# A change to a kernel

A Trainium2 kernel in raw Bass. Each change is traced through the code before it is run; then its result is given, and at the end why.

## The inputs

From the reference program:

~~~python
D_MODEL = 1024
BATCH = 1
SEQ = 512
DEPTH = 2
GRID_W = 64
CTX_LEN = 256
HEAD_DIM = 64
GQA_Q_HEADS = 8
GQA_KV_HEADS = 2
GQA_GROUP = GQA_Q_HEADS // GQA_KV_HEADS
DIFF_HEADS = 4
DIFF_V_DIM = 2 * HEAD_DIM
CONV_CH = 512
CONV_WIDTH = 31
D_FF = -(-8 * D_MODEL // (3 * 256)) * 256
Q_BLOCK = 128
ROPE_THETA = 10000.0
EPS = 1e-6
ATTN_SCALE = HEAD_DIM ** -0.5
GQA_Q_W = GQA_Q_HEADS * HEAD_DIM
GQA_KV_W = GQA_KV_HEADS * HEAD_DIM
DIFF_QK_W = DIFF_HEADS * 2 * HEAD_DIM
DIFF_V_W = DIFF_HEADS * DIFF_V_DIM
CONV_IN_W = 2 * CONV_CH
IN_WIDTHS = (GQA_Q_W, GQA_KV_W, GQA_KV_W, DIFF_QK_W, DIFF_QK_W, DIFF_V_W, CONV_IN_W)
D_IN = sum(IN_WIDTHS)
IN_OFFSETS = tuple(int(v) for v in np.cumsum(IN_WIDTHS)[:-1])
N_BRANCH = 3
kernel_name = "hybrid_gqa_diffattn_conformer_prefix_dit"
~~~

The reference program's inputs, by name, type and shape:

~~~text
x: float32 [1, 512, 1024]
c: float32 [1, 1024]
ctx: float32 [1, 256, 1024]
c_ctx: float32 [1024]
w_mod: float32 [2, 1024, 6144]
b_mod: float32 [2, 6144]
g_norm1: float32 [2, 1024]
w_in: float32 [2, 1024, 3328]
w_gate: float32 [2, 1024, 3072]
b_gate: float32 [2, 3072]
g_q_gqa: float32 [2, 64]
g_k_gqa: float32 [2, 64]
g_q_diff: float32 [2, 64]
g_k_diff: float32 [2, 64]
lambda_q1: float32 [2, 64]
lambda_k1: float32 [2, 64]
lambda_q2: float32 [2, 64]
lambda_k2: float32 [2, 64]
g_subln: float32 [2, 128]
w_dw: float32 [2, 31, 512]
b_dw: float32 [2, 512]
g_conv_ln: float32 [2, 512]
b_conv_ln: float32 [2, 512]
w_a: float32 [2, 512, 1024]
w_b: float32 [2, 512, 1024]
w_c: float32 [2, 512, 1024]
w_out: float32 [2, 1024, 1024]
g_norm2: float32 [2, 1024]
w_ffn_in: float32 [2, 1024, 5632]
w_ffn_out: float32 [2, 2816, 1024]
~~~

## The kernel

This version passes the check below. Parts that the changes do not touch are left out, as marked.

~~~python
from contextlib import ExitStack, contextmanager
import math
import numpy as np
import concourse.bass as bass
from concourse import mybir
F32 = mybir.dt.float32
F32R = mybir.dt.float32r
ALU = mybir.AluOpType
ACT = mybir.ActivationFunctionType
AX_X = mybir.AxisListType.X
P = 128
D = 1024
KC = D // P
DEPTH = 2
LAT, CTX = 512, 256
TOK = LAT + CTX
# ... lines 17 to 39 left out
GROUPS = [[(0, 4), (4, 4), (8, 4), (12, 4), (16, 4), (20, 2)], [(0, 8), (8, 8), (16, 6)]]
SLOTS, STAGES = 3, 2
OPS = ("A11", "S3", "A12", "S1", "S2", "A22", "S4")
# ... lines 43 to 45 left out
def plain(l, g):
    return 0 if l == 0 and g else GROUPS[l][g][1]
# ... lines 48 to 53 left out
MOD_GROUP = 256
MOD_GROUPS = 6 * D // MOD_GROUP
MOD_FIRST = 2 * D // MOD_GROUP
SH1, SC1, GT1, SH2, SC2, GT2 = range(6)
# ... lines 58 to 71 stand in the diff
V_BGATE = V_G + DEPTH * 2 * KC * 2
V_GQK = V_BGATE + DEPTH * 24
V_GSUB = V_GQK + DEPTH * 4
V_BDW = V_GSUB + DEPTH
# ... lines 76 to 81 left out
class Counts:
    def __init__(self, banks):
        self.n, self.loops, self.banks = {}, [], banks
    def at(self, name, off=0):
        v = self.n.get(name, 0) + off
        for i, per in self.loops:
            if per.get(name):
                v = i * per[name] + v
        return v
    def pair(self, name, off=0):
        return self.banks[name][self.n.get(name, 0) + off]
    def step(self, name, k=1):
        self.n[name] = self.n.get(name, 0) + k
# ... lines 95 to 114 left out
def weight_tiles(upto=None):
# ... lines 116 to 122 left out
        for g, (_, n) in enumerate(GROUPS[l]):
# ... lines 124 to 130 left out
        at = len(weight_tiles(l)) + len(merge_order(l)) + KC
        for g, (k0, n) in enumerate(GROUPS[l]):
# ... lines 133 to 148 left out
def build(nc, xT, vecs, consts, wdw, w_mod, w_in, w_gate, w_br, w_out, w_fi, w_fo, out):
    x_next = nc.dram_tensor("x_next", (P, KC, LAT), F32).ap()
    with ExitStack() as ctx:
        def sb(name, shape, dt):
            return ctx.enter_context(nc.sbuf_tensor(name, shape, dt))
        sems = {}
        def S(name):
            if name not in sems:
                sems[name] = ctx.enter_context(nc.semaphore("s_" + name))
            return sems[name]
# ... lines 159 to 170 left out
        X = sb("X", [P, KC, TOK], F32)
        M = sb("M", [P, KC * TOK], F32)
# ... lines 173 to 175 left out
        G = sb("G", [P, TOK], F32)
# ... lines 177 to 187 left out
        SC = sb("SC", [P, KC, 2], F32)
# ... lines 189 to 203 left out
        pairs = lambda t: t[:, 0:3 * P].rearrange("p (k m d) -> p k m d", k=3, m=2)
# ... lines 205 to 208 left out
        MM = M[:, 0:KC * TOK].rearrange("p (k t) -> p k t", k=KC)
# ... lines 210 to 225 left out
        SOON_RAW = [[soon(o) for o in (18, 20, 22)], [soon(o) for o in (0, 2, 4, 9)]]
        SOON_SUM = [[soon(6), soon(12)], [soon(15), soon(18)]]
        GV = [[M[:, D * o:D * (o + 1)] for o in at_] for at_ in ((1, 2), (1, 2), (1, 2), (1,), (2,), (1,), (2,))]
# ... lines 229 to 231 left out
        ps = lambda n, w: ctx.enter_context(nc.psum_tensor(n, [P, w], F32))
        acc = [ps("acc0", 512), ps("acc1", 512)]
        aux = [ps("aux0", 512), ps("aux1", 512)]
# ... lines 235 to 251 left out
        nr = lambda l: len(ranges(l, False))
# ... lines 253 to 258 left out
        def next_tiles(l, j):
            wide, slim = ranges(l, True), ranges(l, False)
# ... lines 261 to 277 left out
        def last_slots(l, j):
            return {name: s for s, ends in enumerate(slot_ends(l, j)) for name, _, last in ends if last}
        def glu_count(l, j):
            pieces = [len(stream_pieces(0, n_tok(k))) for k in range(DEPTH)]
            return 4 * sum(pieces[:l]) + max(0, j - 4) * pieces[l]
        def qk_count(l, j):
            return 13 * l + (2 + j if j < 4 else 5 + 2 * (j - 3))
        def squared(l, what, j, n):
            before = sum(len(ranges(k, w)) * (HEADS if not w else 5) for k in range(l) for w in (False, True))
# ... lines 287 to 291 left out
        def raws(l, kind, g, i):
            steps = raw_steps()
            done = sum(n for _, _, n in steps[:[v[:2] for v in steps].index((kind, (g, i)))])
            n = dict((v[:2], v[2]) for v in steps)[kind, (g, i)]
            return range(done, done + n) if l == 0 else range(0)
        def raw_steps():
# ... lines 298 to 313 stand in the diff
            return dict(tile=2, acc=2 * nr(l))
        def madds(l, b, j):
            return 1 + sum(2 * KC * nr(k) for k in range(l)) + ((b - 1) * KC + j + 1) * nr(l)
        def ahead_store(l, j, a, w):
            if l:
                return X[:, AHEAD[l].index(j), a:a + w]
            o = CC * XW + AHEAD[l].index(j) * n_tok(l) + a
            return X1[:, o:o + w]
        def ahead_all(l):
            if l:
                return X[:, 0:len(AHEAD[l]), 0:n_tok(l)]
            return X1[:, CC * XW:CC * XW + len(AHEAD[l]) * n_tok(l)]
# ... lines 326 to 331 stand in the diff
        def conv_halves(l):
            w = conv_width(l)
            return [(0, w // 2 + w % 2), (w // 2 + w % 2, w // 2)]
# ... lines 335 to 337 left out
        X1 = X[:, :, :].rearrange("p k t -> p (k t)")
        def XC(l, ch):
            if l:
                return X[:, 2 * ch:2 * ch + 2, LAT:TOK]
            return X1[:, ch * XW:ch * XW + conv_width(l)]
        def XC_half(l, ch, i):
            a, w = conv_halves(l)[i]
            return X[:, 2 * ch + i, LAT:TOK] if l else X1[:, ch * XW + a:ch * XW + a + w]
# ... lines 346 to 351 left out
        banks = {"acc": [], "aux": []}
        at = {}
# ... lines 354 to 406 left out
        def _(sp):
            c = Counts(banks)
            def tile(src, n):
# ... lines 410 to 412 left out
                for h, (a, w) in enumerate(halves(n)):
# ... lines 414 to 418 left out
                    sp.dma_start(STG[:, s, a:a + w], src[:, a:a + w]).then_inc(S(f"w_load{s}_{h}"), 16)
                c.step("tile")
            def raw(i):
                n, k = divmod(i, KC)
                l, part = LATER[n]
                g = l * MOD_GROUPS + part * 4
                if i == 0:
                    sp.wait_ge(S("t_ready"), 2)
                if i >= RAW_SLOTS:
                    sp.wait_ge(S("gv"), 2 * (i - RAW_SLOTS + 1))
                if i == KC + 1:
                    sp.wait_ge(S("t_ready"), 4)
                src = w_mod[g:g + 4, k // 4, :, k % 4 * MOD_GROUP:(k % 4 + 1) * MOD_GROUP].rearrange("g p c -> p g c")
                sp.dma_start(RAW(i).rearrange("p (g c) -> p g c", g=4), src).then_inc(S(f"raw{i % RAW_SLOTS}"), 16)
            def soon_raws(*tiles):
                for i in tiles:
# ... lines 435 to 440 left out
                    g = SOON[n] * 4
                    src = w_mod[g:g + 4, k // 4, :, k % 4 * MOD_GROUP:(k % 4 + 1) * MOD_GROUP].rearrange("g p c -> p g c")
                    sp.dma_start(SOON_RAW[n][k % slots].rearrange("p (g c) -> p g c", g=4), src).then_inc(S(f"soon{n}_{k % slots}"), 16)
# ... lines 444 to 447 left out
            def pair_load(p):
                l, g, f, _ = pair_list[p]
                before = [v for v in range(p) if turn_of(v) == turn_of(p)]
                for n in range(4):
# ... lines 452 to 454 left out
                        t = next(v for v in reversed(loads) if v < c.at("tile") and load_no[v] % STAGES == n // 2)
                        sp.wait_ge(S("w_split"), made(t, 1))
                    elif n == 0 and turn_of(p) and not before:
# ... lines 458 to 467 stand in the diff
            sp.dma_start(V[:, :], vecs[:, 0:V_LAM]).then_inc(S("vecs"), 16)
            sp.dma_start(LAMS, vecs[:, V_LAM:VECS]).then_inc(S("lams"), 16)
            sp.dma_start(K[:, K_ONES:CONSTS], consts[:, K_ONES:CONSTS]).then_inc(S("consts"), 16)
            for i in range(2):
                sp.dma_start(X[:, 4 * i:4 * i + 4, :], xT[:, 4 * i:4 * i + 4, :]).then_inc(S(f"x{i}"), 16)
# ... lines 473 to 478 left out
            for l in range(DEPTH):
                for t in [0, 2, 1, 3, *range(4, 10)][2 if l == 0 else 0:]:
                    tile(w_in[l, t], KC * P)
                    if l and t == 3:
                        sp.wait_ge(S("x_done"), l)
                        sp.dma_start(x_next, X[:, :, 0:LAT]).then_inc(S("saved"), 16)
# ... lines 485 to 491 left out
                for kind, b, j in merge_order(l):
# ... lines 493 to 499 left out
                    if l == 0 and kind == "branch" and b == 2:
                        soon_raws(*{1: (0, 1, 2), 6: (3, 4, 5), 7: (6, 7)}.get(j, ()))
                    if kind == "branch" and (b, j) == (2, KC - 1):
# ... lines 503 to 506 left out
                for j in c.repeat(sp, 4, per_out(l)):
                    for s in range(2):
                        tile(w_out[l, j * 2 + s], KC * P)
                        if l == 0:
                            soon_raws(*{3: (8, 9, 10, 11), 5: (12, 13), 6: (14, 15)}.get(j * 2 + s, ()))
                    ks = slice(2 * j, 2 * j + 2)
                    if l == 0:
                        sp.dma_start(X[:, ks, :], xT[:, ks, :]).then_inc(S(f"x_back{j}"), 16)
                    else:
                        sp.dma_start(X[:, ks, 0:LAT], x_next[:, ks, :]).then_inc(S(f"x_back{j}"), 16)
                for g, (k0, n) in enumerate(GROUPS[l]):
# ... lines 518 to 528 stand in the diff
                            lows_made(pairs[-2])
# ... lines 530 to 539 stand in the diff
                    sp.wait_ge(S("s_add"), 4 * len(pair_list))
                    sp.dma_start(K[:, 0:K_ONES], consts[:, 0:K_ONES]).then_inc(S("angles"), 16)
            for j in range(KC):
                sp.wait_ge(S("x_out"), j + 1)
                sp.dma_start(out[:, j, :], X[:, j, 0:LAT]).then_inc(S("stored"), 16)
            sp.wait_ge(S("stored"), 16 * KC)
        @block.gpsimd
        def _(pool):
            c = Counts(banks)
# ... lines 549 to 622 left out
        def _(pe):
# ... lines 624 to 645 left out
            def close_aux(mm):
                mm.then_inc(S("aux_full"), 1)
# ... lines 648 to 650 left out
            def wait_free(kind, *uses):
                for u in uses:
                    b, n = banks[kind][u]
                    pe.wait_ge(S(f"{kind}_free{b}"), n + 2)
# ... lines 655 to 660 left out
            def feature_pair(p):
                l, g, f, x = pair_list[p]
                w = HALF
                for i in range(7):
                    if i == 0 and p:
                        pe.wait_ge(S("mix_read"), mix_read(p - 1, "g"))
                    elif i == 1 and p:
                        pe.wait_ge(S("mix_made"), mix_made(p - 1, "c21"))
                    elif i == 2:
                        pe.wait_ge(S("mix_read"), mix_read(p, "y"))
                    elif i == 3 and p:
                        pe.wait_ge(S("mix_made"), mix_made(p - 1, "c12"))
                    elif i == 4 and p:
                        pe.wait_ge(S("mix_made"), mix_made(p - 1, "u"))
                    elif i == 5:
                        pe.wait_ge(S("mix_read"), mix_read(p, "z"))
                    elif i == 6:
# ... lines 678 to 684 stand in the diff
                    pe.wait_ge(S(low), value)
                    hi_, lo_ = half_slot(WHI, x + i), half_slot(WLO, x + i)
                    first = i in (0, 1, 3, 4)
                    for k in range(4):
# ... lines 689 to 692 left out
            def tile(kn, moving, rngs, ready=None, again=None, between=None, name=None, where=None, gate=False):
                s = c.at("tile") % SLOTS
                where = where or (len(rngs) - 1, kn // 2)
                for n, (a, w) in enumerate(rngs):
                    dst = open_aux() if gate else open_acc()
                    for k in range(kn):
# ... lines 699 to 702 left out
                        if again and n == 1:
                            pe.wait_ge(S(again[0]), again[1] + k + 1)
# ... lines 705 to 715 left out
            def tile_pair(rngs, others, ready, name, other, sem="h_ready", lag=0, ahead={}):
# ... lines 717 to 747 left out
                tile(KC, normed, ranges(l, False), between=between, where=where, name=(l, b, j, "gate"), gate=True)
# ... lines 749 to 804 left out
            def turn_soon(n):
# ... lines 806 to 808 left out
                else:
                    pe.wait_ge(S("soon_sum"), n)
# ... lines 811 to 814 left out
            def turn_cols(n, behind=None):
                pe.wait_ge(S("gv"), 2 * KC * (n + 1))
                if n:
                    pe.wait_ge(S("col_sum"), n)
                if behind is not None:
                    pe.wait_ge(S("mix_made"), mix_made(behind, "c12"))
                    pe.wait_ge(S("mix_read"), mix_read(behind, "g"))
                for s in range(STREAMS[n]):
                    for k in range(KC):
                        t = nc.tensor.transpose(sco[s][:, k * P:(k + 1) * P], GV[n][s][:, k * P:(k + 1) * P], IDENT)
                t.then_inc(S("col_full"), 1)
# ... lines 826 to 884 left out
            def attention(l):
# ... lines 886 to 904 left out
                if l:
                    pe.wait_ge(S("col_sum"), len(LATER))
# ... lines 907 to 910 left out
                for g, (j, i, q, k0) in enumerate(items):
                    if i == 0 and j:
                        chunks = project(j + 1)
                    after = items[g + 1] if g + 1 < len(items) else None
# ... lines 915 to 938 left out
            def norm(l, k, n):
# ... lines 940 to 950 left out
                pe.wait_ge(S("nsq"), c.at("nsq"))
# ... lines 952 to 985 left out
            for l in range(DEPTH):
                if l:
                    norm(l, 0, TOK)
                wide, slim = ranges(l, True), ranges(l, False)
# ... lines 990 to 1037 left out
                tile_pair(slim, slim, KC * l, (l, "out", 0), (l, "out", 1), "msplit", 3)
                for j in range(2, KC):
                    if l == 0 and j in (3, 7):
                        turn_soon(j // 4)
                    tile(KC, normed, slim)
                norm(l, 1, n)
                for g, (k0, m) in enumerate(GROUPS[l]):
                    for f in range(plain(l, g)):
                        if (g, f) == (0, 0):
# ... lines 1047 to 1065 stand in the diff
        def _(act):
            c = Counts(banks)
            split = Counts(banks)
            def wait_acc():
                b, n = c.pair("acc")
# ... lines 1071 to 1073 left out
            def wait_aux():
                b, n = c.pair("aux")
                act.wait_ge(S("aux_full"), c.at("aux") + 1)
# ... lines 1077 to 1084 left out
            def hi_half():
# ... lines 1086 to 1091 left out
                if tile_width[t]:
                    s, i = t % SLOTS, load_no[t]
                    a, w = halves(tile_width[t])[h]
                    act.wait_ge(S(f"w_load{i % STAGES}_{h}"), i // STAGES * 16 + 16)
                    nc.scalar.activation(WHI[:, s, a:a + w], STG[:, i % STAGES, a:a + w], ACT.Copy).then_inc(S("w_hi"), 1)
                else:
# ... lines 1098 to 1101 left out
                    else:
                        act.wait_ge(S(f"pair{turn_of(p)}"), 64 * (loaded_before(p) + 1))
                    nc.scalar.activation(half_slot(WHI, x), pair_store(p, RAW_PLACE[name]), ACT.Copy).then_inc(S("w_hi"), 1)
                split.step("half")
            def block_hi(*names):
                for name in names:
                    act.wait_ge(S("t_add"), BLOCK_SUMS.index(name) + 3)
                    fn(operand(name, 0), block_sum(name), ACT.Copy, sem="t_hi")
            def mid_half_hi(p, j):
                l, g, f, _ = pair_list[p]
                w = HALF
                act.wait_ge(S("mix_made"), mix_made(p, ("m0", "m1")[j]))
                fn(BR4[:, 0, f - GROUPS[l][g][0], w * j:w * j + w], mix("AB"[j]), ACT.Copy, sem="mix_high")
            def second_silu(p):
                l = pair_list[p][0]
                act.wait_ge(S("mix_made"), mix_made(p, "c12"))
                fn(mix("C"), mix("C"), ACT.Silu, sem="mix_silu")
            def feature_pairs_out(ps):
                for p in ps:
# ... lines 1121 to 1133 stand in the diff
                            fn(mix("Z"), BANK["c"][:, 0:w], ACT.Copy, sem="mix_read")
                            if p > ps[0]:
                                mid_half_hi(p - 1, 1)
                        elif i == 2:
# ... lines 1138 to 1142 left out
                if ps:
                    second_silu(ps[-1])
                    mid_half_hi(ps[-1], 1)
            def fn(dst, src, f, sem=None, **kw):
                ins = nc.scalar.activation(dst, src, f, **kw)
                if sem:
                    ins.then_inc(S(sem), 1)
                return ins
# ... lines 1151 to 1155 left out
            def take_aux(use):
                act.wait_ge(S("aux_full"), use + 1)
                return banks["aux"][use][0]
            def evac_norm(l, p, use, a, w, g, kind="acc"):
                b = take(use) if kind == "acc" else take_aux(use)
                src = (acc if kind == "acc" else aux)[b][:, 0:w]
                gain = V_GQK + 4 * l + g
                fn(XS[:, p, a:a + w], src, ACT.Square, sem="xsw")
                fn(XG[:, p, a:a + w], src, ACT.Identity, scale=V[:, gain:gain + 1], bias=EC[:, 2:3], sem=f"{kind}_free{b}")
            def norm_factor(name, n, is_q):
# ... lines 1166 to 1168 left out
                for i, (a, w) in enumerate(sum_parts(n)):
# ... lines 1170 to 1173 left out
                    act.wait_ge(S(f"aux_free{b}"), banks["aux"][u][1] + 2)
# ... lines 1175 to 1182 left out
            def values_hi(name, kv):
                for i in range(2):
                    b = take_aux(at[name, i])
                    if name[1] == 0:
                        fn(VGH[:, 3 * i:3 * i + 3], pairs(aux[b]), ACT.Copy, sem="vhi")
# ... lines 1188 to 1202 left out
            def grouped_lo(l, g, j, q, m):
                b = take(at[l, g, "o", m])
                rows, lows = (slice(n * HEAD, n * HEAD + HEAD) for n in (m, 1 - m))
                fn(X[rows, j, q - P:q + P], acc[b][lows, 0:256], ACT.Copy, sem="glo")
# ... lines 1207 to 1212 left out
            def sub_factor(l, g):
# ... lines 1214 to 1217 left out
                act.wait_ge(S(f"aux_free{b}"), banks["aux"][u][1] + 2)
                fn(o, o, ACT.Exp, scale=-0.5, sem="orr")
            def evac_gate(l, b, j, use, dst, a, w):
# ... lines 1221 to 1223 left out
                fn(dst, (acc if acc_ else aux)[bank][:, 0:w], ACT.Identity, bias=V[:, o:o + 1],
                   sem=f"{'acc' if acc_ else 'aux'}_free{bank}")
            def branch_hi(l, k):
                if k >= 4:
                    act.wait_ge(S("od"), 4 * nb(0) * (l > 0) + (k - 3) * nb(l))
                fn(PAIR[:, HOME[k], 0, 0:n_tok(l)], X[:, k, 0:n_tok(l)], ACT.Copy, sem="bhi")
# ... lines 1230 to 1234 left out
            def attention(l):
# ... lines 1236 to 1243 left out
                def slot(j, s, later=False):
                    if j == HEADS:
                        rngs = dict(next_tiles(l, j))
# ... lines 1247 to 1262 left out
                    rngs = dict(next_tiles(l, j))
# ... lines 1264 to 1292 left out
                for g, (j, i, q, k0) in enumerate(items):
                    after = items[g + 1] if g + 1 < len(items) else None
# ... lines 1295 to 1317 left out
                    elif i % 2:
                        b = take(at[l, g, "o"])
                        fn(X[:, j, q - P:q + P], acc[b][:, 0:256], ACT.Copy, sem="oraw")
                        fn(OSQ, acc[b][:, 0:256], ACT.Square, sem=f"acc_free{b}")
# ... lines 1322 to 1343 left out
                fn(MROW[g % 2], sco[0][0:4, 512 * (g % 2):512 * (g % 2) + MOD_GROUP], ACT.Copy, sem="mod_row")
                c.step("mod")
                c.step("modt", 2)
# ... lines 1347 to 1352 stand in the diff
                    b, before = banks[kind][at[(l, "out", j), i]]
                    act.wait_ge(S(f"{kind}_free{b}"), before + 2)
                fn(MM[:, j, 0:n], X[:, j, 0:n], ACT.Square, sem="nsq")
            gated = []
            def gate(l, b, j):
                for r, (a, w) in enumerate(ranges(l, False)):
                    if gated:
                        u = at[(*gated[-1], "br"), r]
                        act.wait_ge(S(f"acc_free{banks['acc'][u][0]}"), banks["acc"][u][1] + 2)
                    bank = take_aux(at[(l, b, j, "gate"), r])
# ... lines 1363 to 1366 left out
            def gate_ahead(l, j, r):
                a, w = ranges(l, False)[r]
                evac_gate(l, 2, j, at[(l, 2, j, "gate"), r], ahead_store(l, j, a, w), a, w)
            def conv_square(l, ch):
                c.step("lcen")
                act.wait_ge(S("lcen"), c.at("lcen"))
                fn(US(l, ch), XC(l, ch), ACT.Square, sem="lsq")
            def conv_root(l):
                w0 = conv_width(l)
                for i, (a, w) in enumerate(conv_halves(l)):
# ... lines 1377 to 1379 left out
                    act.wait_ge(S(f"acc_free{b_}"), banks["acc"][u][1] + 2)
# ... lines 1381 to 1390 left out
            def merged_hi(l, k):
                act.wait_ge(S("madd"), madds(l, 2, k))
                fn(H[:, 0, k, 0:n_tok(l)], MM[:, k, 0:n_tok(l)], ACT.Copy, sem="mhi")
            def root_parts(l, k, n):
                for i, (a, w, _) in enumerate(norm_parts(n)):
# ... lines 1396 to 1398 left out
                    act.wait_ge(S(f"aux_free{b}"), banks["aux"][u][1] + 2)
                    fn(R[:, a:a + w], R[:, a:a + w], ACT.Exp, scale=-0.5, sem="nrs")
            def norm_root(n):
                for i, (a, w) in enumerate(halves(n)):
                    b = wait_acc()
                    fn(R[:, a:a + w], acc[b][:, 0:w], ACT.Ln, scale=1.0 / D, bias=EC[:, 0:1], sem=f"acc_free{b}")
                    act.wait_ge(S(f"acc_free{b}"), c.pair("acc", -1)[1] + 2)
                fn(R[:, 0:n], R[:, 0:n], ACT.Exp, scale=-0.5, sem="nrs")
            def gained_hi(l, k, j, n):
                for a, w, s in norm_parts(n):
                    c.step("ngm")
                    act.wait_ge(S("ngm"), c.at("ngm"))
                    sh = MOD[:, l, SH1 if k == 0 else SH2, j, s:s + 1]
# ... lines 1412 to 1418 stand in the diff
                    for j in range(KC):
                        if j < 2:
                            first_row(j + 2)
# ... lines 1422 to 1428 left out
                for j in range(1, KC):
                    c.step("ntm")
                    act.wait_ge(S("ntm"), c.at("ntm"))
                    for a, w, s in stream_pieces(0, n):
                        sh = MOD[:, l, SH1 if k == 0 else SH2, j, s:s + 1]
                        fn(MM[:, j, a:a + w], MM[:, j, a:a + w], ACT.Identity, scale=A[:, l, k, j, s:s + 1], bias=sh, sem="naf")
                        c.step("naf")
                    act.wait_ge(S("naf"), c.at("naf"))
                    fn(H[:, 0, j, 0:n], MM[:, j, 0:n], ACT.Copy, sem="nhi")
# ... lines 1438 to 1462 left out
            for j in range(KC):
                if j % 4 == 0:
                    act.wait_ge(S(f"x{j // 4}"), 16)
                fn(MM[:, j, :], X[:, j, :], ACT.Square, sem="nsq")
# ... lines 1467 to 1469 left out
            for l in range(DEPTH):
                wide, slim = ranges(l, True), ranges(l, False)
# ... lines 1472 to 1495 left out
                for b in range(2):
                    for j in range(KC):
# ... lines 1498 to 1507 left out
                        if b == 0 and j < EARLY:
                            for i in ([0, 1] if j == 0 else [j + 1] if j + 1 < EARLY else []):
                                bank, before = banks["acc"][at[(l, HEADS, f"m{i}"), nr(l) - 1]]
                                act.wait_ge(S(f"acc_free{bank}"), before + 2)
                                fn(MM[:, 4 + i, 0:n], MM[:, 4 + i, 0:n], ACT.Sigmoid, sem="presig")
# ... lines 1513 to 1516 left out
                slim = ranges(l, False)
# ... lines 1518 to 1578 left out
                for g, (k0, m) in enumerate(GROUPS[l]):
                    for f in range(plain(l, g)):
# ... lines 1581 to 1598 left out
                        if (l, g, f) == (0, 0, plain(0, 0) - 1):
                            block_hi("T4")
                    feature_pairs_out(pairs_of(l, g))
                    squares = l < DEPTH - 1 and g == len(GROUPS[l]) - 1
                    if squares:
                        exp_set()
                    for j in range(KC):
                        hi()
                        if squares and j == 1:
                            act.wait_ge(S("gv"), 2 * RAWS)
# ... lines 1609 to 1616 stand in the diff
            def wait_acc():
                b, n = c.pair("acc")
                dve.wait_ge(S("acc_full"), c.at("acc") + 2)
                c.step("acc")
# ... lines 1621 to 1627 left out
            def rope(p, uses, kind="acc"):
                for u in uses:
                    b, n = banks[kind][u]
                    dve.wait_ge(S(f"{kind}_free{b}"), n + 2)
# ... lines 1632 to 1650 left out
            def values_lo(name, kv):
                for i in range(2):
                    b, _ = banks["aux"][at[name, i]]
# ... lines 1654 to 1666 left out
            def turned_lo(name, dst, col, k0):
                for i in range(2 if k0 == 0 else 1):
                    b, _ = banks["aux"][at[name, i]]
# ... lines 1670 to 1675 left out
            def grouped_sum(l, g, j, q, m):
                b, _ = banks["acc"][at[l, g, "o", m]]
# ... lines 1678 to 1712 left out
            def branch_lo(l, k):
# ... lines 1714 to 1716 left out
                tt(PAIR[:, HOME[k], 1, 0:n], X[:, k, 0:n], PAIR[:, HOME[k], 0, 0:n].bitcast(F32), ALU.subtract).then_inc(S("bsplit"), 1)
# ... lines 1718 to 1740 left out
            def attention(l):
# ... lines 1742 to 1765 left out
                for g, (j, i, q, k0) in enumerate(items):
                    after = items[g + 1] if g + 1 < len(items) else None
# ... lines 1768 to 1803 left out
            def mod_group(g):
# ... lines 1805 to 1807 left out
                src = v4(sco[1], 0, 2, 4)
                bias = V[:, bass.ds(g * 4 + V_BMOD, 4)].rearrange("p (k s) -> p k s", s=2)
                tt(dst, src[:, :, 0:2], bias, ALU.add).then_inc(S("mod_part"), 1)
                dve.wait_ge(S("mod_part"), c.at("mod"))
                tt(dst, src[:, :, 2:4], dst, ALU.add).then_inc(S("mod_sum"), 1)
            def weigh_raw(i):
                n, k = divmod(i, KC)
                dve.wait_ge(S(f"raw{i % RAW_SLOTS}"), 16 * (i // RAW_SLOTS) + 16)
                if k == 0 and n:
                    dve.wait_ge(S("col_full"), TURNED_BEFORE[n])
                w = RAW(i)
                for u in range(2):
                    if STREAMS[n] == 2:
                        src, dst, gain = w, GV[n][u], SC[:, k, u:u + 1]
                    else:
                        src, dst, gain = w[:, 512 * u:512 * (u + 1)], GV[n][0][:, 512 * u:512 * (u + 1)], SC[:, k, 0:1]
                    if k == 0:
                        nc.vector.tensor_scalar(dst, src, gain, None, ALU.mult).then_inc(S("gv"), 1)
                    else:
                        dve.wait_ge(S("gv"), 2 * (i - 1) + u + 1)
                        nc.vector.scalar_tensor_tensor(dst, src, gain, dst, ALU.mult, ALU.add).then_inc(S("gv"), 1)
            def weigh_soon(i):
                n, k = divmod(i, KC)
                slots = SOON_SLOTS[n]
                dve.wait_ge(S(f"soon{n}_{k % slots}"), 16 * (k // slots) + 16)
                for u in range(2):
                    src, dst, gain = SOON_RAW[n][k % slots], SOON_SUM[n][u], SC[:, k, u:u + 1]
                    if k == 0:
                        nc.vector.tensor_scalar(dst, src, gain, None, ALU.mult).then_inc(S("soon_w"), 1)
                    else:
                        dve.wait_ge(S("soon_w"), 2 * (i - 1) + u + 1)
                        nc.vector.scalar_tensor_tensor(dst, src, gain, dst, ALU.mult, ALU.add).then_inc(S("soon_w"), 1)
            def soon_sum(n):
# ... lines 1841 to 1847 left out
                tt(dst, dst, bias, ALU.add).then_inc(S("soon_sum"), 1)
            def col_sum(n):
                l, part = LATER[n]
                dve.wait_ge(S("col_full"), n + 1)
                dst = MOD[:, l, part, :, 0:STREAMS[n]]
                bias = V[:, V_BMOD:V_G].rearrange("p (l a k s) -> p l a k s", l=DEPTH, a=6, s=2)[:, l, part, :, 0:STREAMS[n]]
                for s in range(STREAMS[n]):
                    own("col_part", nc.vector.tensor_reduce(dst[:, :, s], v4(sco[s], 0, KC, P), AX_X, ALU.add))
                tt(dst, dst, bias, ALU.add).then_inc(S("col_sum"), 1)
# ... lines 1857 to 1881 left out
            def norm(l, k, n):
                if (l, k) != (0, 0):
                    dve.wait_ge(S("mod_sum"), c.at("mod") + 1)
                    dve.wait_ge(S("soon_sum"), len(SOON))
                    if l:
                        dve.wait_ge(S("col_sum"), 7 if k else 3)
# ... lines 1888 to 1897 left out
                def lo(j):
                    c.step("nhi")
                    dve.wait_ge(S("nhi"), c.at("nhi"))
                    tt(H[:, 1, j, 0:n], MM[:, j, 0:n], H[:, 0, j, 0:n].bitcast(F32), ALU.subtract).then_inc(S("h_ready"), 1)
                if (l, k) == (0, 0):
                    for j in range(KC):
# ... lines 1904 to 1910 left out
                        for i in {1: (0,), 2: (1,), 3: (2, 3), 5: (4, 5), 7: (6, 7)}.get(j, ()):
# ... lines 1912 to 1914 left out
                for j in range(1, KC):
                    tt(MM[:, j, 0:n], X[:, j, 0:n], R[:, 0:n], ALU.mult).then_inc(S("ntm"), 1)
# ... lines 1917 to 1921 left out
                lo(KC - 1)
            def add_square(j, n):
                c.step("nsq")
# ... lines 1925 to 1939 stand in the diff
                            X[:, j, s:s + m], src[:, s - a:s - a + m], MOD[:, l, part, j, st:st + 1],
                            X[:, j, s:s + m], ALU.mult, ALU.add).then_inc(S(f"{kind}_free{b}" if k == len(ps_) - 1 else "xpart"), 1)
            def weight_sum(p, name):
                raw_ = lambda v: pair_store(p, RAW_PLACE[v])
                if name == "S1":
                    dve.wait_ge(S(f"pair{turn_of(p)}"), 64 * (loaded_before(p) + 1))
                else:
                    dve.wait_ge(S("s_add"), c.at("s_add"))
                if name == "S4":
                    low, value = low_ready(p, OPS.index("A12"))
                    dve.wait_ge(S(low), value)
                elif name in ("S1", "S2") and p:
                    low, value = low_ready(p - 1, OPS.index(name))
                    dve.wait_ge(S(low), value)
                elif name == "S1":
                    dve.wait_ge(S("gv"), 2 * KC)
                a, b, op = {"S1": ("A21", "A22", ALU.add), "S3": ("A11", "A21", ALU.subtract),
                            "S2": ("A22", "S3", ALU.subtract), "S4": ("A12", "S2", ALU.subtract)}[name]
                tt(raw_(name), raw_(a), raw_(b), op).then_inc(S("s_add"), 1)
                c.step("s_add")
            def weight_low(p, i):
                x = pair_list[p][3] + i
                dve.wait_ge(S("w_hi"), x + 1)
                tt(half_slot(WLO, x), pair_store(p, RAW_PLACE[OPS[i]]), half_slot(WHI, x).bitcast(F32), ALU.subtract).then_inc(S("s_low"), 1)
# ... lines 1964 to 1970 left out
            def block_lows(*names):
                for name in names:
                    dve.wait_ge(S("t_hi"), BLOCK_SUMS.index(name) + 1)
                    tt(operand(name, 1), block_sum(name), operand(name, 0).bitcast(F32), ALU.subtract).then_inc(S("t_ready"), 1)
            def mid_half_lo(p, j):
                l, g, f, _ = pair_list[p]
# ... lines 1977 to 1979 left out
                tt(BR4[:, 1, k, w * j:w * j + w], mix("AB"[j]), BR4[:, 0, k, w * j:w * j + w].bitcast(F32),
                   ALU.subtract).then_inc(S("mid_chunks" if j else "mid_half"), 1)
# ... lines 1982 to 1986 left out
            def feature_pairs_out(ps):
                for p in ps:
                    l, g, _, _ = pair_list[p]
# ... lines 1990 to 1993 left out
                    if q:
                        weight_sum(q, "S1")
                        weight_sum(q, "S3")
                    if p > ps[0]:
                        second_product(p - 1)
                    if q:
                        weight_sum(q, "S2")
                    if p > ps[0]:
                        mid_half_lo(p - 1, 1)
                    if q:
                        weight_low(q, 0)
# ... lines 2005 to 2007 left out
                    if q:
                        weight_low(q, 1)
                    done(4)
                    dve.wait_ge(S("mix_read"), mix_read(p, "y"))
                    tt(mix("Y"), mix("Y"), bank("b"), ALU.add).then_inc(S("mix_made"), 1)
# ... lines 2013 to 2030 stand in the diff
            def all_evacuated():
                for back in (1, 2):
                    b, n = c.pair("acc", -back)
                    dve.wait_ge(S(f"acc_free{b}"), n + 2)
            for name in ("madd", "mod_sum", "mid_chunks", "mid_half"):
# ... lines 2036 to 2059 left out
            for i in range(KC):
                c.step("nsq")
                dve.wait_ge(S("nsq"), c.at("nsq"))
# ... lines 2063 to 2066 left out
            for l in range(DEPTH):
                wide, slim = ranges(l, True), ranges(l, False)
# ... lines 2069 to 2084 left out
                def merge(b, j):
                    for r, (a, w) in enumerate(slim):
                        u = at[(l, b, j, "br"), r]
                        bank, before = banks["acc"][u]
                        gate = G[:, a:a + w]
                        if b == 0 and j < EARLY:
                            gate = MM[:, 4 + j, a:a + w]
                            dve.wait_ge(S("presig"), EARLY * l + j + 1)
                        elif b == 2 and j in AHEAD[l]:
                            gate = ahead_store(l, j, a, w)
# ... lines 2095 to 2099 left out
                        if b == 0:
                            tt(MM[:, j, a:a + w], gate, acc[bank][:, 0:w], ALU.mult).then_inc(S(f"acc_free{bank}"), 1)
                        else:
                            dve.wait_ge(S("madd"), c.at("madd") + 1)
                            tt(T[:, a:a + w], gate, acc[bank][:, 0:w], ALU.mult).then_inc(S(f"acc_free{bank}"), 1)
                            dve.wait_ge(S(f"acc_free{bank}"), before + 2)
                            tt(MM[:, j, a:a + w], MM[:, j, a:a + w], T[:, a:a + w], ALU.add).then_inc(S("madd"), 1)
# ... lines 2107 to 2110 left out
                def merged_lo(k):
                    c.step("mhi")
                    dve.wait_ge(S("mhi"), c.at("mhi"))
                    tt(H[:, 1, k, 0:n], MM[:, k, 0:n], H[:, 0, k, 0:n].bitcast(F32), ALU.subtract).then_inc(S("msplit"), 1)
# ... lines 2115 to 2204 left out
                for g, (k0, m) in enumerate(GROUPS[l]):
                    for f in range(plain(l, g)):
                        c.step("acc", nr(l))
                        for i, (a, w) in enumerate(slim):
                            name = "mid_chunks" if i == len(slim) - 1 else "mid_half"
                            if (g, f) == (0, 0):
                                b_, before = banks["acc"][at[(l, "up", 0), i]]
                                dve.wait_ge(S(f"acc_free{b_}"), before + 2)
                                u = at[(l, "up", 1), i]
                                b_ = banks["aux"][u][0]
                                dve.wait_ge(S("aux_full"), u + 1)
                                dve.wait_ge(S(name), c.at(name) + 1)
                                tt(T[:, a:a + w], G[:, a:a + w], aux[b_][:, 0:w], ALU.mult).then_inc(S(f"aux_free{b_}"), 1)
                            else:
                                wait_read(dve, c, "acc", nr(l))
# ... lines 2220 to 2226 left out
                            ins.then_inc(S(name), 1)
                            c.step(name)
                        if (l, g, f) == (0, 0, 0):
# ... lines 2230 to 2247 stand in the diff
                        for p in ahead:
                            if j == 5:
                                for name in ("S1", "S3", "S2"):
                                    weight_sum(p, name)
                            elif j == 6:
                                weight_low(p, 0)
                                weight_low(p, 1)
                            else:
                                weight_low(p, 3)
                                weight_sum(p, "S4")
                        if j and l < DEPTH - 1 and g == len(GROUPS[l]) - 1:
                            add_square(j - 1, TOK)
                        if l == DEPTH - 1 and g == len(GROUPS[l]) - 1:
                            for back in range(1, len(slim) + 1):
# ... lines 2262 to 2267 stand in the diff
    from concourse.bass_utils import run_bass_kernel_spmd as _run
    a = {k: np.asarray(v) for k, v in inputs.items()}
    f32 = np.float32
# ... lines 2271 to 2275 left out
    cols = lambda o: list(range(o, o + P))
    order = cols(512) + cols(640)
    for j in range(4):
        order += list(range(64 * j, 64 * j + 64)) + list(range(256 + 64 * j, 256 + 64 * j + 64)) + cols(2304 + P * j)
# ... lines 2280 to 2325 left out
~~~

## The check

Each version is built for the chip and then run in the instruction-level simulator with its race detector on. The run must end, and the outputs must be finite and agree with the reference within bounds. A version can fail by a data race, a semaphore race, a deadlock, NaN or inf, wrong values, a read of memory that it has not written, or a refusal by the build. The simulator fills memory that was never written with NaN and refuses most reads of bytes that still belong to an earlier tile.

## Change 1, to the kernel above

~~~diff
--- before.py
+++ after.py
@@ -58,14 +58,14 @@
 LATER = [(0, GT2), (1, SH1), (1, SC1), (1, GT1), (1, SH2), (1, SC2), (1, GT2)]
 STREAMS = [2, 2, 2, 1, 1, 1, 1]
 RAWS = len(LATER) * KC
-RAW_UP = [0, 6, 3, 0]
-RAW_DOWN = [[2] + [1] * 5 + [0, 0], [1] * 6 + [0, 0], [1, 1, 0, 2, 2, 2, 0, 0], [2] * 6 + [0, 0], [2] * 6 + [0, 0], [2] + [0] * 7]
-TURN_DOWN = {(0, 7): 1, (2, 3): 2, (3, 2): 3, (4, 1): 4, (4, 4): 5, (5, 3): 6}
+RAW_UP = [0, 3, 5, 0]
+RAW_PAIR = [[], [1, 1, 0, 0], [1, 1, 0, 0], [2, 1, 2, 1], [1, 2, 1, 2], [1, 1]]
+RAW_DOWN = [[0, 1, 1, 1, 1, 1, 1, 0]] * 5 + [[0] * 8]
+TURN_DOWN = {(0, 1): 0, (1, 0): 1, (2, 0): 2, (3, 0): 3, (3, 6): 4, (4, 0): 5, (5, 0): 6}
 TURNED_BEFORE = [0, 1, 2, 3, 3, 4, 5]
 RAW_SLOTS = 2
 SOON = [SH2, SC2]
 SOON_SLOTS = [3, 4]
-RAW_LAG = 3
 V_C = 0
 V_BMOD = V_C + KC * 2
 V_G = V_BMOD + DEPTH * 6 * KC * 2
@@ -298,16 +298,9 @@
             out = []
             for g in range(len(GROUPS[0])):
                 out += [("up", (g, f), RAW_UP[f]) for f in range(plain(0, g))]
+                out += [("pair", (g, i), n) for i, n in enumerate(RAW_PAIR[g])]
                 out += [("down", (g, j), RAW_DOWN[g][j]) for j in range(KC)]
             return out
-        def raws_upto(group, kind, i):
-            places = [v[:2] for v in raw_steps() if v[1][0] == group]
-            at_ = places.index((kind, (group, i))) + 1 - RAW_LAG // (2 if kind == "up" else 1)
-            if (kind, i) == ("down", KC - 1):
-                at_ = len(places)
-            if at_ <= 0:
-                return 0
-            return raws(0, places[at_ - 1][0], group, places[at_ - 1][1][1]).stop
         def paired(l, j):
             return j == 0
         def per_out(l):
@@ -326,6 +319,12 @@
         def wait_read(eng, c, kind, *backs):
             for back in backs:
                 b, n = c.pair(kind, -back)
+                eng.wait_ge(S(f"{kind}_free{b}"), n + 2)
+        def down_banks(g, j):
+            kind = "aux" if j % 2 else "acc"
+            return [(kind, *banks[kind][at[("down", g, j), i]], at[("down", g, j), i]) for i in range(nr(0))]
+        def down_read(eng, g, j):
+            for kind, b, n, _ in down_banks(g, j):
                 eng.wait_ge(S(f"{kind}_free{b}"), n + 2)
         def conv_width(l):
             return UW - TAPS if l == 0 else LAT
@@ -458,10 +457,11 @@
                         sp.wait_ge(S("t_ready"), 4)
                     src = w_fi[l, 2 * f + n // 2][:, 512 * (n % 2):512 * (n % 2) + 512]
                     sp.dma_start(pair_store(p, n), src).then_inc(S(f"pair{turn_of(p)}"), 16)
-            def raws_behind(*step):
-                while c.at("raw") < raws_upto(*step):
-                    raw(c.at("raw"))
-                    c.step("raw")
+            def raws_for(*step, upto=RAWS):
+                if step[0] == 0:
+                    for i in list(raws(*step))[c.at("raw") - raws(*step).start:upto]:
+                        raw(i)
+                        c.step("raw")
             def first_groups(i):
                 for n in (2 * i, 2 * i + 1):
                     sp.dma_start(FIRST[:, 2 * n:2 * n + 2, :], w_mod[first[n]].rearrange("q p d -> p q d")).then_inc(S(f"f_load{n}"), 16)
@@ -518,11 +518,16 @@
                     for f in range(plain(l, g)):
                         for s in range(2):
                             tile(w_fi[l, f * 2 + (2 * k0 + s)], KC * P)
-                        if l == 0:
-                            raws_behind(g, "up", f)
+                            if l == 0 and (f, s) == (2, 1):
+                                raws_for(l, "up", g, 1, upto=2)
+                            elif l == 0 and (f, s) == (3, 0):
+                                raws_for(l, "up", g, 1)
+                            elif l == 0 and (f, s) == (3, 1):
+                                raws_for(l, "up", g, 2, upto=1)
                     pairs, after = pairs_of(l, g), pairs_of(l, g + 1)
-                    for p in pairs[2:]:
+                    for i, p in enumerate(pairs[2:]):
                         pair_load(p)
+                        raws_for(l, "pair", g, 1 + i)
                     c.step("tile", 7 * len(pairs) // 2)
                     for j in range(KC):
                         if j < STAGES and pairs:
@@ -530,10 +535,20 @@
                         if j == 4 and after:
                             pair_load(after[1])
                         tile(w_fo[l, j][:, k0 * P:(k0 + n) * P], n * P)
-                        if l == 0:
-                            raws_behind(g, "down", j)
+                        if (l, g) == (0, 0) and j < 3:
+                            raws_for(l, "up", g, 2, upto=(2, 1, 1)[j])
+                        if l == 0 and j == 1 and len(pairs) == 4:
+                            raws_for(l, "pair", g, 3)
+                        if l == 0 and j >= 2:
+                            raws_for(l, "down", g, j - 2)
+                    if l == 0:
+                        raws_for(l, "down", g, KC - 2)
+                        raws_for(l, "down", g, KC - 1)
                     if after:
                         pair_load(after[0])
+                        raws_for(l, "pair", g + 1, 0)
+                        if len(after) == 2:
+                            raws_for(l, "pair", g + 1, 1)
                 if l == 0:
                     low, value = low_ready(len(pair_list) - 1, OPS.index("S2"))
                     sp.wait_ge(S(low), value)
@@ -678,7 +693,7 @@
                         pe.wait_ge(S("mix_made"), mix_made(p, "v"))
                     name = OPERANDS[i]
                     if p == pairs_of(l, g)[0] and i in (0, 1, 3, 4):
-                        pe.wait_ge(S("col_sum"), 1 + sum(v < (g, 0) for v in TURN_DOWN))
+                        pe.wait_ge(S("col_sum"), sum(v < (g, 0) for v in TURN_DOWN))
                     if p == first_pair[l] and name in BLOCK_SUMS:
                         pe.wait_ge(S("t_ready"), BLOCK_SUMS.index(name) + 1)
                     low, value = low_ready(p, i)
@@ -1047,19 +1062,18 @@
                             tile_pair(slim, slim, 2 * KC * l + KC, (l, "up", 0), (l, "up", 1))
                             continue
                         for s in range(2):
-                            if (l, g, f, s) == (0, 0, plain(0, 0) - 1, 1):
-                                pe.wait_ge(S("soon_sum"), len(SOON))
-                                turn_cols(0)
                             tile(KC, normed, slim)
                     for p in pairs_of(l, g):
                         feature_pair(p)
                     c.step("tile", 7 * len(pairs_of(l, g)) // 2)
                     for j in range(KC):
                         if l == 0 and (g, j) in TURN_DOWN:
+                            if g == 0:
+                                pe.wait_ge(S("soon_sum"), len(SOON))
                             turn_cols(TURN_DOWN[g, j], max(pairs_of(l, g), default=None))
                         if l == 0:
                             tile(m, lambda s, k: BR4[:, s, k, :], slim, ready=("mid_half", 1 + k0) if j == 0 else None,
-                                 again=("mid_chunks", 1 + k0) if j == 0 else None)
+                                 again=("mid_chunks", 1 + k0) if j == 0 else None, name=("down", g, j), gate=j % 2)
                         else:
                             tile(m, mid, slim, ready=("mid_chunks", 1 + FC * l + k0) if j == 0 else None)
         @block.scalar
@@ -1121,13 +1135,13 @@
                     l, _, _, x = pair_list[p]
                     w = HALF
                     for i in range(7):
-                        if i == 0 and p > ps[0]:
-                            second_silu(p - 1)
                         act.wait_ge(S("mix_full"), 7 * p + i + 1)
                         if i == 0:
                             if p:
                                 act.wait_ge(S("mix_made"), mix_made(p - 1, "c12"))
                             fn(mix("Y"), BANK["a"][:, 0:w], ACT.Copy, sem="mix_read")
+                            if p > ps[0]:
+                                second_silu(p - 1)
                         elif i == 1:
                             if p > first_pair[l]:
                                 act.wait_ge(S("mix_made"), mix_made(p - 1, "b"))
@@ -1347,6 +1361,9 @@
             def square(l, j, n):
                 wait_read(act, c, "acc", *range(1, nr(l) + 1))
                 fn(MM[:, j, 0:n], X[:, j, 0:n], ACT.Square, sem="nsq")
+            def square_down(g, j):
+                down_read(act, g, j)
+                fn(MM[:, j, :], X[:, j, :], ACT.Square, sem="nsq")
             def square_out(l, j, n):
                 for i in range(nr(l)):
                     kind = "aux" if j else "acc"
@@ -1412,7 +1429,10 @@
                     fn(H[:, 0, j, a:a + w], MM[:, j, a:a + w], ACT.Identity, bias=sh, sem="ngh")
             def norm(l, k, n):
                 if (l, k) != (0, 0):
-                    square(l, KC - 1, n)
+                    if k:
+                        square(l, KC - 1, n)
+                    else:
+                        square_down(len(GROUPS[0]) - 1, KC - 1)
                     root_parts(l, k, n)
                 if (l, k) == (0, 0):
                     norm_root(n)
@@ -1609,8 +1629,9 @@
                         if squares and j == 3:
                             act.wait_ge(S("col_full"), len(LATER))
                         if squares and j:
-                            square(l, j - 1, TOK)
-                        c.step("acc", nr(l))
+                            square_down(g, j - 1)
+                        if l or j % 2 == 0:
+                            c.step("acc", nr(l))
         @block.vector
         def _(dve):
             c = Counts(banks)
@@ -1925,15 +1946,18 @@
                 dve.wait_ge(S("nsq"), c.at("nsq"))
                 if j:
                     own("nadd", tt(MM[:, 0, 0:n], MM[:, 0, 0:n], MM[:, j, 0:n], ALU.add))
-            def residual(l, j, rngs, part, paired=False):
+            def residual(l, j, rngs, part, paired=False, down=None):
                 for i, (a, w) in enumerate(rngs):
-                    if paired:
+                    if down is not None and j % 2:
+                        _, b, _, u = down_banks(down, j)[i]
+                        dve.wait_ge(S("aux_full"), u + 1)
+                    elif paired:
                         u = at[(l, "out", 1), i]
                         dve.wait_ge(S("aux_full"), u + 1)
                         b = banks["aux"][u][0]
                     else:
                         b = wait_acc()
-                    kind, src = ("aux", aux[b]) if paired else ("acc", acc[b])
+                    kind, src = ("aux", aux[b]) if paired or down is not None and j % 2 else ("acc", acc[b])
                     ps_ = stream_pieces(a, w)
                     for k, (s, m, st) in enumerate(ps_):
                         nc.vector.scalar_tensor_tensor(
@@ -2013,18 +2037,19 @@
                     dve.wait_ge(S("mix_made"), mix_made(p, "u"))
                     dve.wait_ge(S("mix_made"), mix_made(p, "v"))
                     tt(mix("B"), mix("Y"), mix("Z"), ALU.add).then_inc(S("mix_made"), 1)
-                    if q:
-                        weight_low(q, 3)
                     done(5)
                     tt(mix("A"), mix("Y"), bank("c"), ALU.add).then_inc(S("mix_made"), 1)
                     dve.wait_ge(S("mix_read"), mix_read(p, "g"))
                     dve.wait_ge(S("mix_made"), mix_made(p, "c21"))
                     tt(mix("A"), mix("A"), mix("G"), ALU.mult).then_inc(S("mix_made"), 1)
-                    if q:
-                        weight_sum(q, "S4")
                     done(6)
                     tt(mix("C"), mix("Y"), bank("d"), ALU.add).then_inc(S("mix_made"), 1)
                     mid_half_lo(p, 0)
+                    if q:
+                        weight_low(q, 3)
+                        weight_sum(q, "S4")
+                    for i in raws(l, "pair", g, p - ps[0]):
+                        weigh_raw(i)
                 if ps:
                     second_product(ps[-1])
                     mid_half_lo(ps[-1], 1)
@@ -2230,18 +2255,18 @@
                             block_sums(l, "T2", "T4")
                             block_lows("T1", "T3", "T2")
                         for i in raws(l, "up", g, f) if l == 0 else ():
-                            if i == KC:
-                                col_sum(0)
                             weigh_raw(i)
                         if (l, g, f) == (0, 0, plain(0, 0) - 1):
                             block_lows("T4")
                     feature_pairs_out(pairs_of(l, g))
+                    if l == g == 0:
+                        col_sum(0)
                     if g == 0:
                         dve.wait_ge(S("col_sum"), 7 if l else 1)
                     for j in range(KC):
-                        if l == 0 and (g, j) in TURN_DOWN:
+                        if l == 0 and TURN_DOWN.get((g, j)):
                             col_sum(TURN_DOWN[g, j])
-                        residual(l, j, slim, GT2)
+                        residual(l, j, slim, GT2, down=None if l else g)
                         for i in raws(l, "down", g, j) if l == 0 else ():
                             weigh_raw(i)
                         ahead = pairs_of(l, g + 1)[0:1] if j >= 5 else []
@@ -2262,6 +2287,8 @@
                                 wait_read(dve, c, "acc", back)
                             dve.sem_inc(S("x_out"), 1)
                     all_evacuated()
+                    if l == 0:
+                        down_read(dve, g, KC - 1)
                 dve.sem_inc(S("x_done"), 1)
 def kernel(**inputs):
     import concourse.bacc as _bacc
~~~

### Trace

1. The diff in order.
   - Constants: new `RAW_UP`, `RAW_PAIR`, `RAW_DOWN`, `TURN_DOWN`. `RAW_LAG` goes.
   - `raw_steps` gains "pair" steps. `raws_upto` is removed.
   - `down_banks` and `down_read` look up acc/aux banks of a down tile.
   - SP: `raws_behind` becomes `raws_for(*step, upto=RAWS)`, on the counter "raw", semaphores `raw0`/`raw1` and `gv`. Its calls are spread over the up, pair and down loads.
   - PE: the `col_sum` threshold drops its 1+. `turn_cols(0)` moves to down (0,1). Odd down tiles of layer 0 go to aux.
   - ACT: `second_silu` moves after the Y copy. `square_down` is added, and acc is stepped on even j only.
   - DVE: `residual` reads aux for odd j. `weight_low(q, 3)` and `weight_sum(q, "S4")` move later. Raws are weighed per pair. `col_sum(0)` sits before the first residual.

2. Totals first. `plain(0, 0)` is 4 and `plain(0, g)` is 0 for g > 0, so the up steps give 0+3+5+0 = 8. The pair steps give 0+2+2+6+6+2 = 18. Down gives 5*6 = 30. The sum is 56, equal to `RAWS` = 7*8. The layout is up(0,1) = 0..2, up(0,2) = 3..7, down(0,1) = 8, and so on to down(0,6) = 13, then pair(1,0) = 14. The numbering agrees on both sides, since SP and DVE take it from the same `raws`.

3. `turn_cols(0)` and `col_sum(0)`: DVE waits `col_full` >= 1 before residual j=0, while PE turns at j=1. Can PE reach j=1 with nothing of j=0 evacuated? Down j=0 takes two acc banks and j=1 goes to aux. The turn itself waits only for `gv` >= 16 and `soon_sum` >= 2. DVE does all of raws 0..7 in the up loop, before `col_sum(0)`, so 16 is reachable provided each of those eight raws is loaded. That proviso is tested next.

4. SP loads for raws 0..7. The line is
   `for i in list(raws(*step))[c.at("raw") - raws(*step).start:upto]:`
   The upper bound is an absolute index into the step's list, and not a number of further raws. By hand:
   - (f,s) = (2,1): up(0,1) is [0,1,2], counter 0, slice [0:2], so raws 0 and 1. Counter 2.
   - (3,0): slice [2:56], so raw 2. It waits `gv` >= 2*(2-2+1) = 2. Counter 3.
   - (3,1): up(0,2) is [3,4,5,6,7], slice [0:1], so raw 3, with `gv` >= 4. Counter 4.
   - Down j=0, `upto=(2, 1, 1)[0]` = 2: slice [4-3:2] = [1:2], so raw 4, with `gv` >= 6. Counter 5.
   - Down j=1, upto 1: slice [5-3:1] = [2:1], which is empty. Counter 5.
   - Down j=2, upto 1: slice [2:1], empty again.
   The values 1+2+1+1 add up to five, which fits a reading as counts, but the slice does not apply them that way.

5. Can another call issue raws 5, 6 and 7? At j=2 `raws_for(l, "down", g, 0)` has an empty range starting at 8. At j=3 down(0,1) is [8] and the slice is [5-8:56] = [-3:56], which on a one-element list yields 8. So the next raw is `raw(8)`. No later step's range contains 5, 6 or 7. Those three loads are never issued. Python raises nothing for the empty or negative slices, so this builds.

6. Does DVE need them? In up f=2 it runs
   `for i in raws(l, "up", g, f) if l == 0 else ():` then `weigh_raw(i)` for i = 3..7. `weigh_raw(5)` does
   `dve.wait_ge(S(f"raw{i % RAW_SLOTS}"), 16 * (i // RAW_SLOTS) + 16)`, that is `raw1` >= 16*2+16 = 48. By then `raw1` has increments from raws 1 and 3 only, 32 in all. The next odd raw SP could issue is 9, behind 8.

7. Can SP get to raw 9? `raw(8)` first waits `gv` >= 2*(8-2+1) = 14. DVE has weighed raws 0..4, two increments each, so `gv` is 10. It rises further only when DVE passes `weigh_raw(5)`. SP needs 14 from DVE and DVE needs 48 from SP. SP may even stop sooner, on the split of a later w_fo tile; the result is the same.

8. Could another queue move the counters? `gv` is incremented in `weigh_raw` only among the printed lines, and `raw0`/`raw1` in `raw` only. DVE's queue is in order (the Trainium skill's PSUM page gives VectorE a strict FIFO), so f=3 of the up loop never runs, its mid chunk is never made, and PE cannot complete down j=0 of group 0. The stall spreads to all engines.

9. Could a fault come before the stall? Raw 2 is issued after tile (3,0) is loaded, while DVE wants it at f=1. That tile's stage needs only the split of the tile two loads earlier, which does not follow from f=1's `weigh_raw`; the exact interleave of ACT's `hi` is in lines left out. Any circle there would be the same class of failure. Raws 2..4 reuse a slot only after `gv` shows the previous occupant weighed, so no overwrite is open.

10. The remaining places are briefly checked. For odd j `residual` waits `aux_full` >= u+1 and releases `aux_free`, and `square_down` and the final `down_read` wait for that release. The later S4 still precedes the next feature's need for it, since PE waits by `low_ready`. `col_sum(0)` stands before residual 0, matching the `col_sum` thresholds without the 1+. None of these is reached in a run that stops in up f=2 of group 0.

11. Forecast: the certain fault, on every schedule, is the missing loads of raws 5..7. DVE waits at `raw1` >= 48 with 32 delivered, and SP waits for `gv` 14 with 10 delivered. The run should stop in a deadlock, before the new aux alternation or the pair-stage raws come into play.

Verdict before the run: it deadlocks (chance of passing: 4 in 100).

### Result

The version deadlocked.

~~~text
DeadlockException: Deadlock detected!
simulate(): machine quiescent with 17 timeline(s) still parked — deadlock:
  core 0 I-1958: parked on SemWait { wait: SyncWait { sync_type: semaphore, id: 155, ant_name: Some("s_w_hi"), wait_mode: sem_ge_imm, wait_value: Some(201), wait_reg: None }, receive_overhead_ns: 35 }
  core 0 I-19803: parked on SemWait { wait: SyncWait { sync_type: semaphore, id: 164, ant_name: Some("s_acc_free1"), wait_mode: sem_ge_imm, wait_value: Some(89), wait_reg: None }, receive_overhead_ns: 4 }
  core 0 I-24773: parked on SemWait { wait: SyncWait { sync_type: semaphore, id: 137, ant_name: Some("s_raw1"), wait_mode: sem_ge_imm, wait_value: Some(48), wait_reg: None }, receive_overhead_ns: 11 }
[cut]
~~~

## Trying a fix

Steps 4 to 7 found it: DVE is parked at `s_raw1` >= 48, which is `weigh_raw(5)`. The cut message shows no SP line. `upto` must bound the further raws after the counter, as the tuple `(2, 1, 1)` intends, so one slice serves every call.

~~~diff
--- before.py
+++ after.py
@@ -460,5 +460,5 @@
             def raws_for(*step, upto=RAWS):
                 if step[0] == 0:
-                    for i in list(raws(*step))[c.at("raw") - raws(*step).start:upto]:
+                    for i in list(raws(*step))[c.at("raw") - raws(*step).start:][:upto]:
                         raw(i)
                         c.step("raw")
~~~

The calls now issue raws 0 and 1, then 2, 3, 4 and 5, 6, 7, so the counter is 8 when down(0,1) begins and no slice starts below zero. Raw 7 follows the load of down tile 2, while DVE is still in up f=2; that load needs the split of down tile 0, whose place on ACT is left out. The aux alternation and pair raws also run for the first time. The placement fits, so passing is likelier than not. Chance of passing: 77 in 100.

The patched version passed the check.

The run confirms that the loads and waits complete with the patch in the simulator; it was not run on a chip. The patch cures the fault: raws 5, 6 and 7 are issued, with no added wait and no overlap of the change given up. That ACT's left-out split order lets down tile 2 load is borne out only by the pass. No other printed call needs mending, though `raws_for` still accepts a negative slice start silently.

## Why change 1 failed

The rule comes from the code: in a slice `[start:upto]` the bound is an absolute end inside the step's list, while the calls with `(2, 1, 1)[j]` pass it counts of further raws. Before the change `raws_behind` looped while the counter stood below `raws_upto`, which at the last down tile of a group covers all of the group's raws, so a raw put off by one call was caught up by a later one.

A chip would hang as well, because no printed line supplies the missing increment; the Trainium skill's page on debugging hangs names unsatisfiable semaphore waits as a usual cause.

The trace in hindsight. The forecast was right, and steps 4 to 7 decided it. Step 1 is too wide in one place: "acc is stepped on even j only" and the aux reads for odd j hold for layer 0 alone, since the lines read `if l or j % 2 == 0:` and `down=None if l else g`.

Step 9 left open the circle around raw 2, resting on left-out lines of ACT's `hi`. Step 10 leaned on `low_ready`, whose body is left out. The patched version keeps those lines and passes, which settles both doubts for the simulator. The printed part of the message holds no wait on `gv`, so that half of the circle rests on the recount; step 11 states it flatly, where step 7 rightly allows that SP stopped sooner, on a split. The message gives instruction numbers and no engines; that no printed line is SP's, as the text before the patch has it, follows from the code, where SP waits on none of `s_w_hi`, `s_acc_free1` and `s_raw1`.

To carry over. When loads are spread over several calls through a slice with a running counter, work out each slice with numbers, check whether the bound is a count or an absolute end, and match the loads issued to those consumed.
